# A change to a kernel

A Trainium2 kernel in raw Bass. Each change is traced through the code before it is run; then its result is given, and at the end why.

## The inputs

From the reference program:

~~~python
D_MODEL = 1024
BATCH = 1
SEQ = 512
DEPTH = 2
GRID_W = 64
CTX_LEN = 256
CHUNK = 128
A_HEADS = 4
A_HEAD_DIM = 128
A_W = A_HEADS * A_HEAD_DIM
B_GROUPS = 4
B_GROUP_DIM = 128
B_W = B_GROUPS * B_GROUP_DIM
AB_IN = 3 * A_W + 2 * B_W
AB_OUT = A_W + B_W
C_HEADS = 16
C_KV_HEADS = 4
C_GROUP = C_HEADS // C_KV_HEADS
C_HEAD_DIM = 64
C_Q_W = C_HEADS * C_HEAD_DIM
C_KV_W = C_KV_HEADS * C_HEAD_DIM
C_IN = 2 * C_Q_W + 2 * C_KV_W
WINDOW = 128
Q_BLOCK = 128
ROPE_BASE = 10000.0
NORM_EPS = 1e-6
NEG_INF = -1e30
N_EVEN = (DEPTH + 1) // 2
N_ODD = DEPTH // 2
DEPTH_2 = 1
N_META = 16
SSD_HEAD_DIM = 64
SSD_INNER = D_MODEL
SSD_HEADS = SSD_INNER // SSD_HEAD_DIM
SSD_GROUPS = 2
SSD_STATE = 128
SSD_CONV = 4
SB_HEAD_DIM = 64
SB_WIDTH = D_MODEL
SB_HEADS = SB_WIDTH // SB_HEAD_DIM
MIX_WIDTH = SSD_INNER + SB_WIDTH
D_FF = 256 * ((8 * D_MODEL // 3 + 255) // 256)
FFN_CONV = 3
EPS = 1e-6
XBC_WIDTH = SSD_INNER + 2 * SSD_GROUPS * SSD_STATE
OFF_Z = 0
OFF_XBC = OFF_Z + SSD_INNER
def setup_inputs(seed=0):
    out = dict(first_inputs(seed))
    for name, value in second_inputs(seed + 1).items():
        if name != "x":
            out[name + "_2"] = value
    return out
def setup_inputs(seed=0):
    import zlib
    import numpy as np
    out = dict(_drawn_inputs(seed))
    spreads = {}
    factors = {'ctx': 2.9,
     'norm_g': 5.743,
     'v_norm_g': 8.0,
     'spatial_b': 8.0,
     'sink_logit': 8.0,
     'ssd_conv_b_2': 6.845,
     'ffn_conv_b_2': 8.0}
    for name, (base, spread) in spreads.items():
        noise = np.random.default_rng([zlib.crc32(name.encode()), seed]).standard_normal(out[name].shape)
        drawn = base * np.exp(spread * noise) if base else spread * noise
        out[name] = __import__('jax').numpy.asarray(drawn.astype(out[name].dtype))
    for name, factor in factors.items():
        out[name] = (out[name] * factor).astype(out[name].dtype)
    return out
~~~

## The kernel

This version passes the check below. Parts that the changes do not touch are left out, as marked.

~~~python
from contextlib import ExitStack
import numpy as np
import concourse.bass as bass
from concourse import mybir
ALU = mybir.AluOpType
ACT = mybir.ActivationFunctionType
AX = mybir.AxisListType
F32 = mybir.dt.float32
F32R = mybir.dt.float32r
P = 128
D = 1024
KC = D // P
S = 512
# ... lines 14 to 18 left out
TP = PAD + T2
NT = TP // P
# ... lines 21 to 89 left out
def shape_constants():
# ... lines 91 to 95 left out
    before = np.where(r[None, :] < r[:, None], 0.0, NEG)
# ... lines 97 to 114 left out
    first, n = {}, 0
    for name, v in parts.items():
        first[name] = n
        n += v.shape[1]
    return np.ascontiguousarray(np.concatenate(list(parts.values()), 1).astype(np.float32)), first
CONST_FIRST = shape_constants()[1]
def two_blocks(nc, x, c, ctx, c_ctx, norm_g, ada_w, ada_b, w_in_ab, v_norm_g, spatial_w, spatial_b,
# ... lines 122 to 126 left out
    with stack:
# ... lines 128 to 147 left out
        before = sb("before", [P, P])
# ... lines 149 to 250 left out
        v_sb, sb_relu, sb_neg, sb_sum, sb_wT = plan(
            ("v_sb", [P, 2, NT, P]), ("sb_relu", [P, SB_BUFS, T2]), ("sb_neg", [P, SB_BUFS, T2]),
            ("sb_sum", [P, SB_BUFS, T2]), ("sb_wT", [P, SB_BUFS, NT, P]), start=mixer)
        q_odd, = plan(("q_odd", [P, 2, T2]), start=mixer + sum(
            size(shape) for shape in ([P, 2, NT, P], [P, SB_BUFS, T2], [P, SB_BUFS, T2], [P, SB_BUFS, T2], [P, SB_BUFS, NT, P])))
# ... lines 256 to 278 left out
        ps = stack.enter_context(nc.psum_tensor("ps", [P, 8 * 512], F32))
        def bank(b, n=1):
            return ps[:, 512 * b:512 * (b + n)]
# ... lines 282 to 285 left out
        names = """vec_in x_in ctx_in consts_in small_in dft_in vec_turned cols_ready cond_ready x_turned ctx_ready x_ready
# ... lines 287 to 292 left out
            chunk_e seg_ready seg_e ssd_operands ssd_y ssd_state ssd_used
# ... lines 294 to 309 left out
        def all_evacuated(eng, name):
            last = BLOCK0[name] + SLABS[name] // PER[name]
            eng.wait_ge(s_evac[0], 1 + (last + 1) // 2)
            eng.wait_ge(s_evac[1], 1 + last // 2)
# ... lines 314 to 374 left out
        SBU = [(0, 0)] + [(par, blk) for blk in range(1, NT) for par in range(2)]
        SBN = 2 * len(SBU)
        SB_PAIRS = 8
        SB_SKEW = 3
        def sb_unit(u):
            m, v = divmod(u, len(SBU))
            par, blk = SBU[v]
# ... lines 382 to 384 left out
        def sb_out(u):
            m, v = divmod(u, len(SBU))
            return NT * m + (v + 1) // 2
        def sb_outputs(u):
            return u % len(SBU) % 2 == 0
        def sb_out_now(u):
            v = u % len(SBU)
# ... lines 392 to 394 left out
        SB_TAKE = {0: (0, 2, -1), 4: (1, 0, 0), 7: (1, 1, 1), 9: (1, 2, 2), 13: (0, 0, 3), 16: (0, 1, 4)}
        def sb_norm(i):
            if isinstance(i, int) and i == 0:
                return {6: 0, 15: 1}
            if isinstance(i, int):
                return {}
            return {3: 0, 9: 1, 15: 2}
        def sb_norm_chunk(i, j):
            return j if isinstance(i, int) else 3 * i + (j - 1)
# ... lines 404 to 408 left out
        MIX_TAIL = range(len(SBU) + 2, SBN + SB_SKEW)
# ... lines 410 to 430 left out
        def sb_live(i, u):
            return u < SBN and not (u < 0 and isinstance(i, int) and i == 0)
        def sb_wait(eng, what, per, i, n):
            if not isinstance(i, int) or per * i + n > 0:
                eng.wait_ge(s[what], n + per * i)
        def sb_scored(u, last):
            return u < SBN or u == SBN and not last
        def sb_steps(last):
            return SBN + (SB_SKEW if last else 0)
# ... lines 440 to 445 left out
        def _(sp):
# ... lines 447 to 490 left out
            def stream(name, src, begin=0, end=None, beside=None):
                u = 2 if SLABS[name] % 2 == 0 else 1
                g0 = SLAB0[name]
                def load(i, j):
                    if not (isinstance(i, int) and g0 + j + u * i < 2):
                        sp.wait_ge(s["split"], g0 + j - 1 + u * i)
                    sp.dma_start(raw[:, (g0 + j) % 2, :, :], src(i, j)).then_inc(s_raw[(g0 + j) % 2], 16)
# ... lines 498 to 551 left out
            g0 = SLAB0["sb"]
            with sp.Fori(0, 4) as i:
                for j in range(6):
                    sp.wait_ge(s["split"], g0 + j - 1 + 6 * i)
                    c0 = (OFF_Q, OFF_K, OFF_V)[j % 3] + (j // 3) * P
                    sp.dma_start(raw[:, (g0 + j) % 2, :, :], cols_of(w_in_2)[:, :, bass.ds(i * 2 * P + c0, P)])\
                      .then_inc(s_raw[(g0 + j) % 2], 16)
            wo2 = w_out_2.rearrange("(h k p) n -> p h k n", h=2, p=P)
            g0 = SLAB0["wo_2"]
            for j, (h, k) in enumerate(MIX_SLABS):
                sp.wait_ge(s["split"], g0 + j - 1)
                sp.dma_start(raw[:, (g0 + j) % 2, :, :], wo2[:, h, :, k * P:(k + 1) * P])\
                  .then_inc(s_raw[(g0 + j) % 2], 16)
            g0 = SLAB0["up"]
            with sp.Fori(0, FC) as i:
                for h in range(2):
                    sp.wait_ge(s["split"], g0 + h - 1 + 2 * i)
                    sp.dma_start(raw[:, (g0 + h) % 2, :, :], cols_of(w_up_2)[:, :, bass.ds(i * P + h * FF, P)])\
                      .then_inc(s_raw[(g0 + h) % 2], 16)
            sp.dma_start(g_bc[:, :], ffn_post_g_2.partition_broadcast(P)).then_inc(s["g_in"], 16)
            wd = w_down_2.rearrange("(k p) n -> p k n", p=P)
            g0 = SLAB0["down"]
# ... lines 574 to 583 left out
        def _(pool):
# ... lines 585 to 638 left out
            g0 = SLAB0["sb"]
            g0z = SLAB0["z"]
            slab_pairs(SLAB0["wo_c"] // 2, g0z // 2)
            for g in range(g0z // 2 * 2, g0 + 1):
# ... lines 643 to 657 left out
            def ysb_square(m):
                pool.wait_ge(s["sb_y"], NT * (m + 1) + 1)
                gather_square(m, ysb[:, m, :], mix_sq[:, 1, :], s["ysb_sq"])
            for g in range(-2, 24):
                if g <= 0:
                    pool.wait_ge(s["ssd_operands"], (g0 + 3 + g - g0z - 3) // 2 + 1)
                if g >= 3 and g % 3 == 0:
                    pool.wait_ge(s["sb_d"], len(SBU) * (g // 3 - 1) + 8)
                slab((g0 + 3 + g) // 2, (g0 + 3 + g) % 2, True)
                if g == 0:
                    pool.wait_ge(s["ssd_used"], NT + 1)
# ... lines 669 to 677 left out
            last = SLAB0["down"]
            slab_pairs((g0 + 27) // 2, last // 2)
            if last % 2:
                slab(last // 2, 0, True)
            for k in DOWN_ORDER:
                g, slot = DOWN_AT[k], (last + k) % 2
                pool.wait_ge(s_raw[g % 2], 16 * (g // 2) + 16)
                if k < FC - DOWN_TAIL:
                    pool.wait_ge(s["slab_done"], last + k - 1)
# ... lines 687 to 698 left out
        def _(act):
# ... lines 700 to 972 left out
            g0, b0 = SLAB0["xbc"], BLOCK0["xbc"]
            def xbc_pair(i):
                for j in range(2):
                    conv_silu(2 * i + j - 2, j)
                    act.wait_ge(s["slab_done"], g0 + j + 1 + 2 * i)
# ... lines 978 to 992 left out
            for j in range(2):
                xbc_raw(2 + j)
            for j in range(2):
                conv_silu(j, j)
            with act.Fori(2, XC // 2) as i:
                xbc_pair(i)
            conv_silu(XC - 2, 0)
            act.wait_ge(s["dt_ready"], 1)
            nc.scalar.copy(dt_t[0:16, :], xbc[0:16, XC, 0:P]).then_inc(s["chunk_in"], 1)
            act.wait_ge(s["conv_done"], 2 * XC - 4)
            steps(nc.scalar.copy(xst[0][:, 0:XC - 2, :], xbc[:, 0:XC - 2, 0:P]))
            conv_silu(XC - 1, 1)
            act.wait_ge(s["conv_done"], 2 * XC - 2)
            steps.wait()
            nc.scalar.copy(xst[0][:, XC - 2:XC, :], xbc[:, XC - 2:XC, 0:P]).then_inc(s["chunk_in"], 1)
            g0z = SLAB0["z"]
            def take_z(n):
                act.wait_ge(s["slab_done"], g0z + n + 1)
                nc.scalar.copy(two(zs[:, n, PAD:TP]), halves(gemm_ps[0])).then_inc(s["z_evac"], 1)
            g0 = SLAB0["sb"]
            def take(m, kind, done):
                act.wait_ge(s["slab_done"], done)
                if kind == 0:
                    for half in range(2):
                        h = slice(HEAD * half, HEAD * half + HEAD)
                        ins = nc.scalar.activation(two(qs[m][h, half, :]), seg2(gemm_ps[0][h, :]), ACT.Copy,
                                                   scale=ATT_SCALE)
                else:
                    ins = nc.scalar.copy(two((ks, vs)[kind - 1][:, m, :]), seg2(gemm_ps[0]))
                ins.then_inc(s["sb_evac"], 1)
            def clear_other(m):
                for half in range(2):
                    h = slice(HEAD * (1 - half), HEAD * (2 - half))
                    nc.scalar.copy(qs[m][h, half, :], zeros[h, 0:1].to_broadcast([HEAD, T2]))
            def chunk_in(i, j):
                act.wait_ge(s["ssd_used"], max(j, 1) + 2 * i)
                back = bass.ds(i * 2 * P + j * P, P)
                nc.scalar.copy(xst[j % 2][:, :, :], xbc[:, 0:XC, back]).then_inc(s["chunk_in"], 1)
                nc.scalar.copy(dt_t[0:16, :], xbc[0:16, XC, back]).then_inc(s["chunk_in"], 1)
            def chunk(i, j, more):
                act.wait_ge(s["acs_sums"], j + 1 + 2 * i)
                nc.scalar.copy(acs[:, j % 2, :], bank(2)[:, 0:32]).then_inc(s["acs_in"], 1)
                for g in range(2):
                    act.wait_ge(s["chunk_acs"], 2 * j + g + 1 + 4 * i)
                    nc.scalar.activation(cexp[:, 8 * g:8 * g + 8, :].rearrange("p h l -> p (h l)"), bank(2, 2),
                                         ACT.Exp).then_inc(s["chunk_e"], 1)
                    if g == 0 and more:
# ... lines 1040 to 1047 stand in the diff
                    take(0, 1, g0 + 2)
                act.wait_ge(s["dec_in"], j + 1 + 2 * i)
                nc.scalar.activation(dec[:, :], acs[:, j % 2, :], ACT.Exp).then_inc(s["dec_ready"], 1)
                for g in range(2):
                    act.wait_ge(s["seg_ready"], 2 * j + g + 1 + 4 * i)
                    nc.scalar.activation(seg[:, 8 * g:8 * g + 8, :], seg[:, 8 * g:8 * g + 8, :], ACT.Exp)\
                      .then_inc(s["seg_e"], 1)
                if more and 2 * i + j < NT - 2:
                    take_z(2 * (2 * i + j) + 2)
            nc.scalar.preload_act_table_set("natural_log_exp_and_others")
            take_z(0)
            for t in range(NT):
# ... lines 1060 to 1068 stand in the diff
                act.wait_ge(s["sb_in"], SBN * i + u + 1)
                nc.scalar.activation(neg, neg, ACT.Exp).then_inc(s["sb_l"], 1)
                act.wait_ge(s["sb_l"], 2 * SBN * i + 2 * u + 1)
                nc.scalar.activation(neg, neg, ACT.Ln, bias=1.0).then_inc(s["sb_l"], 1)
            def sb_iteration(i, last):
                for u in range(sb_steps(last)):
                    if sb_live(i, u - 2):
                        m, par, blk, nq, q0, nk, buf = sb_unit(u - 2)
                        w_ps, a = sb_bank(u - 2), sb_tile(u - 2, 1)
                        sb_wait(act, "sb_o", 2 * NT, i, sb_out(u - 2 - SB_BUFS) + 1)
                        act.wait_ge(s["sb_wt"], SBN * i + u - 1)
                        ins = nc.scalar.copy(sb_wT[0:META, buf, 0, 0:nq], w_ps[0:META, 0:nq])
                        if blk:
                            ins = nc.scalar.copy(sb_wT[:, buf, 1:1 + blk, :].rearrange("p a n -> p (a n)"),
                                                 w_ps[:, a:a + blk * P])
                        ins.then_inc(s["sb_wc"], 1)
                    if last and u - 1 in MIX_TAIL:
                        done = (u - MIX_TAIL[0]) * MIX_STEP
                        if done % KC == 0:
                            take_early(done // KC - 1)
                    if u in sb_norm(i):
                        j = sb_norm(i)[u]
                        act.wait_ge(s["gated"], sb_norm_chunk(i, j) + 1)
                        act.sem_inc(s["gate"], 1)
                        nc.scalar.activation(ys_hi[:, bass.ds(sb_norm_chunk(i, j), 1), :],
                                             zs[:, bass.ds(sb_norm_chunk(i, j), 1), PAD:TP], ACT.Identity,
                                             scale=cols[:, 0, bass.ds(sb_norm_chunk(i, j) + COL["ssd_norm"], 1)])\
                          .then_inc(s["op_hi"], 1)
                    if sb_live(i, u - 1):
                        m, par, blk, nq, q0, nk, buf = sb_unit(u - 1)
# ... lines 1099 to 1109 stand in the diff
            def take_early(k):
                act.wait_ge(s["slab_done"], g0m + k + 1)
                if k == 0:
                    act.wait_ge(s["gated_sq"], KC)
                    act.wait_ge(s["op_ready"], OP_DONE["ssd"])
                take_mix(k, gemm_ps[0])
            sb_logs(0, 0)
            sb_iteration(0, False)
            with act.Fori(1, SB_PAIRS // 2 - 1) as i:
                sb_iteration(i, False)
            sb_iteration(SB_PAIRS // 2 - 1, True)
            nc.scalar.preload_act_table_set("sqrt_and_others")
            act.wait_ge(s["sb_y"], SB_PAIRS * NT + 1)
            nc.scalar.activation(sq2[:, 0, :], ysb[:, KC - 1, :], ACT.Square).then_inc(s["ysb_last"], 1)
            take_early(MIX_EARLY - 1)
            act.wait_ge(s["mix_scales"], 1)
            nc.scalar.activation(mix_n[:, 25:30], mix_n[:, 20:25], ACT.Sqrt).then_inc(s["mix_sqrt"], 1)
            norm_hi("sbn")
            k0 = NORMS["post"][0]
            for n, k in enumerate(MIX_ORDER):
                if k >= MIX_EARLY:
                    act.wait_ge(s["slab_done"], g0m + KC + n + 1)
                    take_mix(k, mix_ps(k))
                    act.wait_ge(s["mix_a"], k + 1)
                else:
                    act.wait_ge(s["mix_b"], k + 1)
                act.wait_ge(s["sq_used"], 8 * k0 + max(n - 1, 0))
                nc.scalar.activation(sq2[:, n % 2, CUT:T2], mixT[:, k, CUT:T2], ACT.Square).then_inc(s["sq"], 1)
            act.wait_ge(s["post_scales"], 1)
            nc.scalar.activation(stat[:, 0:NT], mix_n[:, 30:35], ACT.Sqrt).then_inc(s["std"], 1)
            k0 = NORMS["ffn"][0]
            def take_x_tok(k):
                act.wait_ge(s["x_tok_turned"], k + 1)
                nc.scalar.copy(x_tok[:, :, k * P:(k + 1) * P], tok4(X_TOK_PS)).then_inc(s["x_tok_taken"], 1)
            def ffn_hi(k):
                act.wait_ge(s["norm_done"], k + 1)
                nc.scalar.activation(u_hi[:, k, CUT:T2], xT[:, k, CUT:T2], ACT.Identity, scale=col("ffn_pre", k))\
                  .then_inc(s["op_hi"], 1)
            ffn_hi(0)
            ffn_hi(1)
            for k in range(KC):
                if k + 2 < KC:
                    ffn_hi(k + 2)
                if k:
                    take_x_tok(k - 1)
                act.wait_ge(s["sq_used"], 8 * k0 + max(k - 1, 0))
                nc.scalar.activation(sq3[:, k % 2, CUT:T2], xT[:, k, CUT:T2], ACT.Square).then_inc(s["sq"], 1)
# ... lines 1157 to 1160 left out
            g0, b0 = SLAB0["up"], BLOCK0["up"]
# ... lines 1162 to 1178 left out
        def _(dve):
# ... lines 1180 to 1596 left out
            def convolve(i, j):
# ... lines 1598 to 1600 left out
                if isinstance(i, int) and i < 2:
# ... lines 1602 to 1644 left out
            dve.sem_inc(s["ssd_used"], 1)
# ... lines 1646 to 1659 left out
            def chunk(i, j, more):
# ... lines 1661 to 1692 left out
                if more:
# ... lines 1694 to 1697 left out
                if not more:
                    ins.then_inc(s["ssd_used"], 1)
# ... lines 1700 to 1705 left out
                nc.vector.tensor_tensor(prev[:, :], prev[:, :], pair_ps[1][:, :], ALU.add).then_inc(s["ssd_used"], 1)
            chunk_start(0, 0)
            with dve.Fori(0, NT // 2) as i:
# ... lines 1709 to 1711 left out
                steps.end(NT // 2)
            chunk(NT // 2, 0, False)
            dve.wait_ge(s["ssd_used"], NT + 1)
            def sb_start(i, u):
                m, par, blk, nq, q0, nk, buf = sb_unit(u)
                neg, relu_u = (a[0:nq, buf, 0:nk] for a in (sb_neg, sb_relu))
                z_u = sb_bank(u)[0:nq, sb_key0(u):sb_key0(u) + nk]
                own, mask = (z_u[:, nk - P:nk], before) if blk else (z_u, before_meta)
                dve.wait_ge(s["sb_scores"], SBN * i + u + 1)
                steps(nc.vector.tensor_tensor(own, own, mask[0:nq, :], ALU.add))
                steps.wait()
                steps(nc.vector.tensor_scalar(relu_u, z_u, 0.0, None, ALU.max))
                steps.wait()
                nc.vector.scalar_tensor_tensor(neg, relu_u, -2.0, z_u, ALU.mult, ALU.add)\
                  .then_inc(s["sb_in"], 1)
            def sb_iteration(i, last):
                for u in range(sb_steps(last)):
                    if u - 1 in sb_norm(i):
                        j = sb_norm(i)[u - 1]
                        if not isinstance(i, int) or j:
                            dve.wait_ge(s["op_hi"], OP_DONE["pre"] + sb_norm_chunk(i, j) + 1)
                        else:
                            dve.wait_ge(s["op_hi"], OP_DONE["pre"] + 1)
                            dve.wait_ge(s["gated"], KC)
                        nc.vector.scalar_tensor_tensor(ys_lo[:, bass.ds(sb_norm_chunk(i, j), 1), :],
                                                       zs[:, bass.ds(sb_norm_chunk(i, j), 1), PAD:TP],
                                                       cols[:, 0, bass.ds(sb_norm_chunk(i, j) + COL["ssd_norm"], 1)],
                                                       ys_hi[:, bass.ds(sb_norm_chunk(i, j), 1), :].bitcast(F32),
                                                       ALU.mult, ALU.subtract)\
                          .then_inc(s["op_ready"], 1)
                    for w in sb_out_now(u - SB_SKEW) if sb_live(i, u - SB_SKEW) else ():
                        m, par, blk, nq, q0, nk, buf = sb_unit(w)
                        n = P if blk else META
                        h = sb_out(w)
                        dve.wait_ge(s["sb_o"], 2 * NT * i + h + 1)
                        o = sb_bank(w)[:, 0:n].unsqueeze(1)
                        nc.vector.tensor_copy(ysb[:, bass.ds(2 * i + m, 1), q0:q0 + n], o).then_inc(s["sb_y"], 1)
                    if sb_live(i, u - 1):
                        m, par, blk, nq, q0, nk, buf = sb_unit(u - 1)
                        relu, neg, total = (a[0:nq, buf, :] for a in (sb_relu, sb_neg, sb_sum))
                        z_ps = sb_bank(u - 1)[0:nq, sb_key0(u - 1):sb_key0(u - 1) + nk]
                        sb_wait(dve, "sb_wt", SBN, i, u - SB_BUFS)
                        dve.wait_ge(s["sb_l"], 2 * SBN * i + 2 * u)
                        steps(nc.vector.tensor_tensor_scan(total[:, nk - 1::-1], relu[:, nk - 1::-1],
                                                           neg[:, nk - 1::-1], 0.0, ALU.add, ALU.add))
                        steps.wait()
                        nc.vector.tensor_tensor(total[:, 0:nk], z_ps, total[:, 0:nk], ALU.subtract)\
                          .then_inc(s["sb_d"], 1)
                    if u % len(SBU) == 1 and u < SBN:
                        m = u // len(SBU)
                        dve.wait_ge(s["sb_vt"], 2 * i + m + 1)
                        steps(nc.vector.tensor_copy(v_sb[0:META, m, 0, :], gemm_ps[0][0:META, 0:P]))
                        steps(nc.vector.tensor_copy(v_sb[:, m, 1:NT, :].rearrange("p t n -> p (t n)"),
                                                    gemm_ps[0][:, P:NT * P]))
                        steps.wait()
# ... lines 1767 to 1775 stand in the diff
                sb_iteration(i, False)
                steps.end(SB_PAIRS // 2 - 2)
            sb_iteration(SB_PAIRS // 2 - 1, True)
            dve.wait_ge(s["mix_sums"], 1)
            sums = pair_ps[1]
            steps(nc.vector.tensor_scalar(mix_n[:, 0:10], sums[:, 0:10], 1.0 / D, EPS, ALU.mult, ALU.add))
            steps.wait()
            steps(nc.vector.reciprocal(mix_n[:, 10:15], mix_n[:, 5:10]))
            steps.wait()
            nc.vector.tensor_tensor(mix_n[:, 20:25], mix_n[:, 0:5], mix_n[:, 10:15], ALU.mult).then_inc(s["mix_scales"], 1)
            steps(nc.vector.tensor_scalar(mix_n[:, 15:20], mix_n[:, 0:5], EPS, None, ALU.mult))
            dve.wait_ge(s["mix_rows"], 1)
            dve.wait_ge(s["slab_done"], SLAB0["wo_2"])
            norm_operand("sbn")
            def add_normed(name, operand=None):
                _, _, _, _, hp = NORMS[name]
                norm_rstd(name)
                for k in range(KC + 2):
                    if k < KC:
                        src, c0, n, gain, _ = norm_sources(name, k)[0]
                        if k >= 3:
                            dve.wait_ge(s["norm_done"], k - 2)
                        nc.vector.scalar_tensor_tensor(hp[:, k % 3, c0:c0 + n], src, gain, rstd_rows(name, c0, n),
                                                       ALU.mult, ALU.mult).then_inc(s["normed"], 1)
                    if 1 <= k <= KC:
                        dve.wait_ge(s["normed"], k)
                        nc.vector.tensor_tensor(xT[:, k - 1, CUT:T2], xT[:, k - 1, CUT:T2], hp[:, (k - 1) % 3, CUT:T2],
                                                ALU.add)\
                          .then_inc(s["norm_done"], 1)
                    if operand and 2 <= k:
                        operand(k - 2)
            def ffn_lo(k):
                dve.wait_ge(s["op_hi"], OP_DONE["sbn"] + k + 1)
                nc.vector.scalar_tensor_tensor(u_lo[:, k, CUT:T2], xT[:, k, CUT:T2], col("ffn_pre", k),
                                               u_hi[:, k, CUT:T2].bitcast(F32), ALU.mult, ALU.subtract).then_inc(s["op_ready"], 1)
            clear_sum("post")
            for n, k in enumerate(MIX_ORDER):
                if k < MIX_EARLY:
                    dve.wait_ge(s["slab_done"], SLAB0["wo_2"] + KC + n + 1)
                    nc.vector.tensor_tensor(two(mixT[:, k, CUT:T2]), two(mixT[:, k, CUT:T2]), seg3(mix_ps(k)), ALU.add)\
                      .then_inc(s["mix_b"], 1)
                add_squares("post", n, n % 2)
            dve.wait_ge(s["ssq"], NORMS["post"][0] + 1)
            nc.vector.scalar_tensor_tensor(mix_n[:, 30:35], pair_ps[1][:, 0:NT], 1.0 / D, mix_n[:, 15:20],
                                           ALU.mult, ALU.add).then_inc(s["post_scales"], 1)
            add_normed("post", ffn_lo)
# ... lines 1822 to 1824 left out
            g0, b0 = SLAB0["up"], BLOCK0["up"]
            with dve.Fori(0, FC) as i:
# ... lines 1827 to 1829 left out
                dve.wait_ge(s["slab_done"], g0 + 1 + 2 * i)
# ... lines 1831 to 1846 left out
                dve.wait_ge(s["slab_done"], g0 + 2 + 2 * i)
# ... lines 1848 to 1874 left out
        def _(pe):
# ... lines 1876 to 1892 left out
            def products(o, hi, lo, w_h, w_l, kn, k0, segs, first, last, slab_end=True, ready=None, rest=None, each=None,
                         of="op_ready", order=None):
                for at_, k in enumerate(order or range(kn)):
# ... lines 1896 to 1899 left out
                    a, z = first and at_ == 0, last and at_ == kn - 1
# ... lines 1901 to 1912 left out
            def gemm(name, hi, lo, segs, ready=None, cuts=((0, KC),), beside=None, odd_segs=None, each=None):
                per, g0, b0 = PER[name], SLAB0[name], BLOCK0[name]
                n = SLABS[name] // per
                u = 2 if n % 2 == 0 else 1
                def body(i, ready=None):
                    for jb in range(u):
                        b = b0 + jb
                        pe.wait_ge(s_evac[b % 2], 1 + b // 2 + (i if u == 2 else 0))
                        for h, (k0, kn) in enumerate(cuts):
                            j = jb * per + h
                            slot = (g0 + j) % 2
                            pe.wait_ge(s["split_half"], g0 + j + 1 + u * per * i)
                            products(gemm_ps[b % 2], hi, lo, w_hi[:, slot, :, :], w_lo[:, slot, :, :], kn, k0,
                                     odd_segs if odd_segs and jb else segs,
                                     h == 0, h == per - 1, ready=ready if jb == 0 else None,
                                     rest=g0 + j + 1 + u * per * i,
# ... lines 1929 to 1935 left out
            def keep_busy(o, n):
                for _ in range(n):
                    mm(o[:, 0:P], zeros[:, :], zeros[:, :], start=True, stop=True)
# ... lines 1939 to 2185 left out
            def values(st):
# ... lines 2187 to 2189 left out
                last = len(tiles) - 1
# ... lines 2191 to 2194 left out
                for b in range(last + 1):
                    for par in range(2):
                        ins = mm(att_out(st)[HEAD * par:HEAD * par + HEAD, :], v_st[:, g % 2, tiles[b], :],
                                 pT[:, (2 * st + par) % PT_BUFS, b * P:(b + 1) * P], start=(b == 0), stop=(b == last))
                        if b == last:
                            ins.then_inc(s["att_out"], 1)
            for st in range(NS + 2):
                if st == 1:
                    all_evacuated(pe, "gc")
                    keep_busy(bank(0), 6)
# ... lines 2205 to 2244 left out
            for n in range(2, XBC_EARLY + 1):
                xbc_slab(n, xp_hi, xp_lo)
            for n in range(XBC_EARLY + 1, XC + 1):
                xbc_slab(n, xn_hi, xn_lo, ready=OP_DONE["y1"] if n == XBC_EARLY + 1 else None)
            all_evacuated(pe, "xbc")
            def slab_chunk(slot, k):
                products(gemm_ps[0], xn_hi, xn_lo, w_hi[:, slot, k:k + 1, :], w_lo[:, slot, k:k + 1, :], 1, k,
                         SEG_2, k == 0, k == KC - 1, k == KC - 1)
            g0z = SLAB0["z"]
            def z_chunks(t, j, k0, k1):
                for k in range(k0, k1):
                    if k == 0:
                        pe.wait_ge(s["split"], g0z + j + 1 + 2 * t)
                        pe.wait_ge(s["z_evac"], j + 1 + 2 * t)
                    slab_chunk((g0z + j) % 2, k)
            z_chunks(0, 0, 0, KC)
            H = 16
            def first_chunks(g, k0, k1):
                for k in range(k0, k1):
                    if k == 0:
                        pe.wait_ge(s["split"], SLAB0["sb"] + 3 + g + 1)
                        pe.wait_ge(s["sb_evac"], 3 + g)
                    slab_chunk((SLAB0["sb"] + 3 + g) % 2, k)
            def chunk_turn(i, j):
                pe.wait_ge(s["chunk_in"], 2 * j + 2 + 4 * i)
                for k in range(KC):
                    nc.tensor.transpose(bank(2, 2)[:, k * P:(k + 1) * P], xst[j % 2][:, k, :], ident[:, :])
                for g in range(2):
                    nc.tensor.transpose(pair_ps[1][:, g * P:(g + 1) * P], xst[j % 2][:, KC + g, :], ident[:, :])
                nc.tensor.transpose(pair_ps[1][:, 2 * P:3 * P], dt_t[:, :], ident[:, :])\
                    .then_inc(s["chunk_turned"], 1)
            def chunk(i, j, more):
                xst_t, xdt_t, t = xst[j % 2], xdt[j % 2], 2 * i + j
                pe.wait_ge(s["chunk_scaled"], j + 1 + 2 * i)
                mm(bank(2)[:, 0:H], tri[:, :], adt[:, :], start=True, stop=True)
                mm(bank(2)[:, H:2 * H], ones[:, :], adt[:, :], start=True, stop=True).then_inc(s["acs_sums"], 1)
                def rows(g):
                    for h in range(8):
                        ins = nc.tensor.transpose(bank(2, 2)[:, h * P:(h + 1) * P],
                                                  acs[:, j % 2, 8 * g + h:8 * g + h + 1].to_broadcast([P, P]),
                                                  ident[:, :])
                    ins.then_inc(s["chunk_acs"], 1)
                def beside(k0, k1):
                    if more:
                        z_chunks(t, 1, k0, k1)
                    else:
                        first_chunks(-2, k0, k1)
                if more:
                    beside(0, 1)
                pe.wait_ge(s["acs_in"], j + 1 + 2 * i)
                rows(0)
                if more:
                    beside(1, 2)
                pe.wait_ge(s["ssd_used"], j + 1 + 2 * i)
                for c in range(2):
# ... lines 2300 to 2305 stand in the diff
                beside(5, KC)
                if not more:
                    first_chunks(-1, 0, KC)
                else:
                    pe.wait_ge(s["seg_sub"], 2 * j + 2 + 4 * i)
                    chunk_turn(i, j + 1)
                    z_chunks(t, 2, 0, KC)
                pe.wait_ge(s["ssd_operands"], j + 1 + 2 * i)
                for h in range(H):
                    o = pair_ps[0][HEAD * (h % 2):HEAD * (h % 2) + HEAD, (h // 2) * P:(h // 2 + 1) * P]
                    mm(o, xdt_t[:, h * HEAD:(h + 1) * HEAD], seg[:, h, :], start=True, stop=False)
                    ins = mm(o, prev[:, h * HEAD:(h + 1) * HEAD], cexp[:, h, :], start=False, stop=True)
                ins.then_inc(s["ssd_y"], 1)
                if not more:
                    return
                pe.wait_ge(s["chunk_b"], j + 2 + 2 * i)
                for g in range(2):
                    ins = mm(pair_ps[1][:, g * S:(g + 1) * S], b_tok[:, j % 2, g * P:(g + 1) * P],
                             xdd[:, g * S:(g + 1) * S], start=True, stop=True)
                ins.then_inc(s["ssd_state"], 1)
            chunk_turn(0, 0)
            keep_busy(bank(4), 9)
            with pe.Fori(0, NT // 2) as i:
                for j in range(2):
                    chunk(i, j, True)
            chunk(NT // 2, 0, False)
            g0 = SLAB0["sb"]
            def sb_chunk(i, g, k):
                if k == 0:
                    pe.wait_ge(s["split"], g0 + 3 + g + 1 + 6 * i)
                    if g % 3:
                        pe.wait_ge(s["sb_evac"], 3 + g + 6 * i)
# ... lines 2338 to 2344 stand in the diff
                held = [w + u // SBN * SBN for w in SB_HELD[u % SBN]]
                outputs = [w for w in held if sb_outputs(w)]
                turned = [w for w in held if not sb_outputs(w)]
                if outputs:
                    sb_wait(pe, "sb_y", 2 * NT, i, sb_out(outputs[-1]) + 2)
                if turned:
                    sb_wait(pe, "sb_wc", SBN, i, turned[-1] + 1)
                z_ps = sb_bank(u)
                if blk == 0:
                    pe.sem_inc(s["gate"], 1)
                    for half in range(2):
                        ins = mm(z_ps[32 * half:32 * half + 32, 0:META], qs[m % 2][:, half, 0:32],
                                 ks[:, m % 2, 0:META], start=True, stop=True)
                else:
                    q_u = qs[m % 2][:, par, q0:q0 + nq]
                    if SB_BANKS[u % SBN][1] == 1:
                        ins = mm(z_ps[:, 0:nk], q_u, ks[:, m % 2, 0:nk], start=True, stop=True)
                    else:
                        mm(z_ps[:, S - META:S], q_u, ks[:, m % 2, 0:META], start=True, stop=True)
                        ins = mm(z_ps[:, S:S + blk * P], q_u, ks[:, m % 2, META:nk], start=True, stop=True)
                ins.then_inc(s["sb_scores"], 1)
            g0m = SLAB0["wo_2"]
            def mix_products(n, k0, k1):
                h, k = MIX_SLABS[n]
                o = gemm_ps[0] if n < MIX_EARLY else mix_ps(k)
                if k0 == 0:
                    pe.wait_ge(s["split"], g0m + n + 1)
                hi, lo = ((ys_hi, ys_lo), (xn_hi, xn_lo))[h]
                slot = (g0m + n) % 2
                products(o, hi, lo, w_hi[:, slot, k0:k1, :], w_lo[:, slot, k0:k1, :], k1 - k0, k0, SEG_3,
                         k0 == 0 and (h == 0 or k < MIX_EARLY), k1 == KC and (h == 1 or k < MIX_EARLY), k1 == KC,
                         ready=OP_DONE["ssd"] if n == KC else None)
            def mix_early(c, n):
                for c in range(c, c + n):
                    if c == 0:
                        pe.wait_ge(s["sb_v"], SB_PAIRS)
                        pe.wait_ge(s["op_ready"], OP_DONE["ssd"])
                    elif c % KC == 0:
                        pe.wait_ge(s["mix_a"], c // KC)
                    mix_products(c // KC, c % KC, c % KC + 1)
            def sb_iteration(i, last):
                first = isinstance(i, int) and i == 0
                chunk = 0 if first else -4
                for u in range(sb_steps(last)):
                    chunks = SB_CHUNKS.get(u, 0) if u <= len(SBU) or not last else 0
                    if first and u == 0:
# ... lines 2391 to 2396 stand in the diff
                            chunk += 1
                        if j == 0 and sb_scored(u + 1, last):
                            sb_scores(i, u + 1)
                    if tail:
                        mix_early(early, MIX_STEP // 2)
                    if u % len(SBU) == 1 and u < SBN:
                        m = u // len(SBU)
                        pe.wait_ge(s["sb_evac"], 3 * m + 3 + 6 * i)
                        for t in range(NT):
                            n, c0 = (META, 0) if t == 0 else (P, META + (t - 1) * P)
# ... lines 2407 to 2412 stand in the diff
                        pe.wait_ge(s["sb_wr"], SBN * i + u)
                        if blk == 0:
                            pe.sem_inc(s["gate"], 1)
                        for t in range(blk + 1):
                            n, c0 = (META, 0) if t == 0 else (P, META + (t - 1) * P)
                            at_ = sb_tile(u - 1, t)
                            ins = nc.tensor.transpose(o[0:n, at_:at_ + nq], sb_sum[0:nq, buf, c0:c0 + n],
                                                      ident[0:nq, 0:nq])
                        ins.then_inc(s["sb_wt"], 1)
                    if tail:
                        mix_early(early + MIX_STEP // 2, MIX_STEP // 2)
                    for w in sb_out_now(u - 2) if sb_live(i, u - 2) else ():
                        m, par, blk, nq, q0, nk, buf = sb_unit(w)
                        o = sb_bank(w)
                        pe.wait_ge(s["sb_wc"], SBN * i + w + 1)
                        if blk == 0:
                            pe.wait_ge(s["sb_v"], 2 * i + m + 1)
                            pe.sem_inc(s["gate"], 1)
                        if blk == 0:
                            for half in range(2):
                                h = slice(HEAD * half, HEAD * half + HEAD)
                                ins = mm(o[h, 0:META], v_sb[:, m % 2, 0, h],
                                         sb_wT[:, buf, 0, 32 * half:32 * half + META], start=True, stop=True)
                        else:
                            for t in range(blk + 1):
                                for half in range(2):
                                    h = slice(HEAD * half, HEAD * half + HEAD)
                                    wb = (buf + half - 1) % SB_BUFS
                                    ins = mm(o[h, 0:P], v_sb[:, m % 2, t, h], sb_wT[:, wb, t, 0:nq],
# ... lines 2442 to 2447 stand in the diff
            sb_iteration(SB_PAIRS // 2 - 1, True)
            pe.wait_ge(s["sb_y"], SB_PAIRS * NT + 1)
            sums = pair_ps[1]
            def mix_sum(c, src):
                for t, (c0, n) in enumerate(TILES_3):
                    ins = mm(sums[0:n, c + t:c + t + 1], src[:, c0:c0 + n], ones[:, 0:1], start=False, stop=True,
                             skip_group_check=True)
                return ins
            mm(sums[:, 0:2 * NT], zeros[:, :], zeros[:, 0:2 * NT], start=True, stop=True)
            pe.wait_ge(s["gated_sq"], KC)
            mix_sum(0, mix_sq[:, 0, :])
            pe.wait_ge(s["ysb_sq"], KC - 1)
            mix_sum(NT, mix_sq[:, 1, :])
            pe.wait_ge(s["ysb_last"], 1)
            mix_sum(NT, sq2[:, 0, :]).then_inc(s["mix_sums"], 1)
            mix_products(5, 0, KC)
            pe.wait_ge(s["mix_sqrt"], 1)
            for t, (c0, n) in enumerate(TILES_3):
                ins = mm(rstd_rows("sbn", c0, n), mix_n[0:n, 25 + t:26 + t].to_broadcast([n, P]), ident[0:n, 0:n],
                         start=True, stop=True)
            ins.then_inc(s["mix_rows"], 1)
            pe.wait_ge(s["mix_a"], MIX_EARLY)
            mix_products(6, 0, KC)
            mix_products(7, 0, KC)
            for n, k in enumerate(MIX_ORDER):
                if k < MIX_EARLY:
                    if k < 2:
                        pe.wait_ge(s["mix_a"], 6 + k)
                    else:
                        pe.wait_ge(s["mix_b"], k - 1)
                mix_products(KC + n, 0, KC)
            pe.wait_ge(s["mix_a"], KC)
            keep_busy(bank(4), 9)
            sums_end("post")
            keep_busy(bank(0), 3)
            sums_rows("post")
            keep_busy(bank(0), 18)
            def turn_x_tok(k):
                if k:
                    pe.wait_ge(s["x_tok_taken"], k)
                for t in range(S // P):
                    ins = nc.tensor.transpose(X_TOK_PS[:, t * P:(t + 1) * P],
                                              xT[:, k, META + t * P:META + (t + 1) * P], ident[:, :])
                ins.then_inc(s["x_tok_turned"], 1)
            def ffn_sums(k):
                k0, _, _, sq, _ = NORMS["ffn"]
                pe.wait_ge(s["sq"], 8 * k0 + k + 1)
# ... lines 2495 to 2571 left out
~~~

## The check

Each version is built for the chip and then run in the instruction-level simulator with its race detector on. The run must end, and the outputs must be finite and agree with the reference within bounds. A version can fail by a data race, a semaphore race, a deadlock, NaN or inf, wrong values, a read of memory that it has not written, or a refusal by the build. The simulator fills memory that was never written with NaN and refuses most reads of bytes that still belong to an earlier tile. The race detector takes semaphore waits and drains, with what follows from them, as order. Queue order serves between TensorE's matmuls and transposes, except in the row-tile case below; on another engine it does not order a compute instruction's write after an earlier compute instruction's read, whatever the distance. It also counts as data races, when nothing orders them, two engines on one PSUM bank and 32-partition quadrant, reads included; two matmuls from different row tiles of one tiling mode into one bank and quadrant; and two Pool instructions in which different Q7 cores both read or both write the same 16 partitions, the cores being counted from each operand's start partition. A wait on an engine's compute instruction covers its earlier compute instructions. Most reads of SBUF or PSUM bytes last written under another tensor's name are refused, padding included.

## Change 1, to the kernel above

~~~diff
--- before.py
+++ after.py
@@ -1040,8 +1040,8 @@
                         chunk_in(i, j + 1)
                     elif g == 0:
                         act.wait_ge(s["ssd_used"], NT)
+                        take(0, 0, g0 + 1)
                         clear_other(0)
-                        take(0, 0, g0 + 1)
                 if more:
                     take_z(2 * (2 * i + j) + 1)
                 else:
@@ -1060,9 +1060,8 @@
                 chunk(t // 2, t % 2, t < NT - 1)
             act.wait_ge(s["z_evac"], KC + 1)
             nc.scalar.activation(zs[:, :, PAD:TP], zs[:, :, PAD:TP], ACT.Silu).then_inc(s["z_silu"], 1)
+            take(0, 2, g0 + 3)
             nc.scalar.preload_act_table_set("natural_log_exp_and_others")
-            act.wait_ge(s["ssd_used"], NT + 1)
-            clear_other(1)
             def sb_logs(i, u):
                 m, par, blk, nq, q0, nk, buf = sb_unit(u)
                 neg = sb_neg[0:nq, buf, 0:nk]
@@ -1099,11 +1098,15 @@
                         total = sb_sum[0:nq, buf, 0:nk]
                         act.wait_ge(s["sb_d"], SBN * i + u)
                         nc.scalar.activation(total, total, ACT.Exp).then_inc(s["sb_wr"], 1)
-                    if u in SB_TAKE and (u <= len(SBU) or not last):
+                    first = isinstance(i, int) and i == 0
+                    if u in SB_TAKE and (u <= len(SBU) or not last) and not (first and u == 0):
                         m, kind, g = SB_TAKE[u]
                         take(m, kind, g0 + 3 + g + 1 + 6 * i)
                     if sb_scored(u + 1, last):
                         sb_logs(i, u + 1)
+                    if first and u == 1:
+                        act.wait_ge(s["ssd_used"], NT + 1)
+                        clear_other(1)
             g0m = SLAB0["wo_2"]
             def take_mix(k, src):
                 nc.scalar.copy(two(mixT[:, k, CUT:T2]), seg3(src)).then_inc(s["mix_a"], 1)
@@ -1767,9 +1770,9 @@
                         dve.sem_inc(s["sb_v"], 1)
                     if sb_scored(u + 1, last):
                         sb_start(i, u + 1)
+            sb_start(0, 0)
             steps(nc.vector.memset(v_sb[:, :, 0, :], 0.0))
             steps(nc.vector.memset(sb_wT[:, :, 0, :], 0.0))
-            sb_start(0, 0)
             sb_iteration(0, False)
             with dve.Fori(1, SB_PAIRS // 2 - 1) as i:
                 steps.begin(i - 1, 2 * (2 + 3 * len(SBU)))
@@ -2300,6 +2303,8 @@
                     ins = mm(pair_ps[1][:, S + P + c * P:S + 2 * P + c * P], xst_t[:, KC + c, :],
                              xst_t[:, KC + 2 + c, :], start=True, stop=True)
                 ins.then_inc(s["chunk_sums"], 1)
+                if not more:
+                    keep_busy(bank(4), 4)
                 beside(2 if more else 0, 5)
                 pe.wait_ge(s["seg_sub"], 2 * j + 1 + 4 * i)
                 rows(1)
@@ -2338,7 +2343,6 @@
                     else:
                         pe.wait_ge(s["sb_v"], 1 + g // 3 + 2 * i)
                 slab_chunk((g0 + 3 + g) % 2, k)
-            pe.wait_ge(s["ssd_used"], NT + 1)
             def sb_scores(i, u):
                 m, par, blk, nq, q0, nk, buf = sb_unit(u)
                 pe.wait_ge(s["sb_evac"], 3 * m + 2 + 6 * i)
@@ -2391,6 +2395,8 @@
                         chunks = 0
                     tail = last and u in MIX_TAIL
                     early = (u - MIX_TAIL[0]) * MIX_STEP
+                    if first and u == 1:
+                        pe.wait_ge(s["ssd_used"], NT + 1)
                     for j in range(max(chunks, 1)):
                         if j < chunks:
                             sb_chunk(i, chunk // KC, chunk % KC)
@@ -2407,6 +2413,8 @@
                             ins = nc.tensor.transpose(gemm_ps[0][0:n, t * P:(t + 1) * P], vs[:, m, c0:c0 + n],
                                                       ident[:, :])
                         ins.then_inc(s["sb_vt"], 1)
+                    if first and u == 1:
+                        keep_busy(bank(7), 6)
                     if sb_live(i, u - 1):
                         m, par, blk, nq, q0, nk, buf = sb_unit(u - 1)
                         o = sb_bank(u - 1)
@@ -2442,6 +2450,7 @@
                                              start=(t == 0), stop=(t == blk))
                         ins.then_inc(s["sb_o"], 1)
             sb_scores(0, 0)
+            keep_busy(bank(7), 4)
             sb_iteration(0, False)
             with pe.Fori(1, SB_PAIRS // 2 - 1) as i:
                 sb_iteration(i, False)
~~~

### Trace

1. Hunks in order.
- ACT last chunk: `take(0, 0, g0 + 1)` now precedes `clear_other(0)`; qs[0], `sb_evac`.
- ACT after Silu: `take(0, 2, g0 + 3)` added; the `ssd_used` wait and `clear_other(1)` removed.
- ACT `sb_iteration`: the u = 0 take is skipped when `first`; the NT + 1 wait and `clear_other(1)` come at u = 1.
- DVE: `sb_start(0, 0)` moves ahead of the memsets of v_sb and sb_wT.
- PE last chunk: `keep_busy(bank(4), 4)` after `chunk_sums`.
- PE: the NT + 1 wait moves from before `sb_scores(0, 0)` to u = 1.
- PE: `keep_busy(bank(7), 6)` at u = 1, and `keep_busy(bank(7), 4)` after `sb_scores(0, 0)`.

2. Sizes. The SBU units and `gemm_ps[0][:, P:NT * P]` fit NT = 5, as does z having 8 slabs: z_chunks runs slab 0, then two per t for t = 0..3, reaching index 8, which is sb slab 0. len(SBU) = 9 and SBN = 18.

3. Can the scores see an uncleared qs[0]? ACT now issues take(0,0) (`sb_evac` 1), clear_other(0), then take(0,1) (`sb_evac` 2). PE reads qs[0] after `wait_ge(s["sb_evac"], 3 * m + 2 + 6 * i)`, which is 2. The increment to 2 belongs to a later ACT instruction, and a wait on it covers the clear. The take and the clear write opposite partition halves for each `half`, so neither overwrites the other. `first_chunks(-2)` needs only `sb_evac` 1, when gemm_ps[0] has been read. That order holds.

4. Is take(0,2) early or counted twice? `SB_TAKE[0]` is (0, 2, -1), whose threshold in trip 0 was g0 + 3 - 1 + 1 = g0 + 3, the new argument. The slab is `first_chunks(-1)`, which needs `sb_evac` 2, supplied by take(0,1) in ACT's last chunk. Increment 3 then comes from take(0,2), and the skip `not (first and u == 0)` removes the old one. A middle trip has a loop register for i, so `first` is False and the take stays. In the last trip, i = 3, it also stays. The next increment is u = 4, value 4, matching `sb_chunk` with g = 1 waiting for 4. PE's transposes of vs wait for 3. The counts agree.

5. Does vs[0] overlay an SSD buffer still live? The write no longer follows ACT's NT + 1 wait. The printed plan at `mixer` lists v_sb, sb_relu, sb_neg, sb_sum, sb_wT and q_odd; vs is not among them. ks and vs are handled as a pair in `take`, and ks is already written before NT + 1. The placement of vs is in left-out lines, but nothing printed puts it over SSD data.

6. Is qs[1] still cleared safely? q_odd lies in the mixer overlay, so it needs NT + 1, and the wait travelled with the clear. ACT reaches it at u = 1, before take(1,0) at u = 4. The first m = 1 score waits for `sb_evac` 5, and increments 4 and 5 are both later ACT instructions than the clear. DVE posts NT + 1 before its own score work, so ACT cannot stall there for ever.

7. ACT has lost its NT + 1 wait before `sb_logs(0, 0)`. Could it write sb_neg over live SSD bytes? It waits for `sb_in`, posted by DVE's `sb_start`, itself after `dve.wait_ge(s["ssd_used"], NT + 1)`. sb_sum is written after `sb_d`, likewise. The chain closes this.

8. DVE memsets. sb_wT is first filled by ACT after `sb_wt`, which follows `sb_wr`, then `sb_d`, a DVE instruction after the memsets. DVE's own v_sb copy at u = 1 follows `steps.wait()` calls in sb_start(0,1) and in the scan step, which cover the memset writes. PE reads v_sb only after `sb_v`. The number of `steps` calls before `steps.begin` is unchanged: two memsets and two from sb_start. No gap appears.

9. `keep_busy(bank(4), 4)`. Is DVE still reading y of chunk 3 from pair_ps[0]? PE has passed `wait_ge(s["ssd_used"], j + 1 + 2 * i)` = 5 with i = 2, j = 0. The count 5 is the initial 1 plus four prev additions, the fourth being chunk 3's on the same DVE queue. The zero products finish as start/stop groups; the chunk's y products then restart with `start=True`. The Trainium skill says matmuls complete in program order, and both use full 128-row operands.

10. PE's delayed wait. Between the last `ssd_y` and u = 1 PE now issues scores(0,0), bank 7 fillers and scores(0,1). What may still be read?
- Banks 2 and 3: DVE's use precedes `ssd_operands`; ACT's `chunk_e` reads precede take(0,1), covered by `sb_evac` 2.
- pair_ps[1]: the last chunk has no state product; its sums feed the operands, ahead of `ssd_operands`.
- pair_ps[0]: DVE reads y until it posts NT + 1 = 6. A score there would be a bank conflict.

11. Which banks do units 0 and 1 use? `SB_BANKS` is left out. Unit 0 has 16 keys and unit 1 has 144, so each fits one bank. Unit 2 is scored inside u = 1, after the new wait, so only units 0 and 1 are exposed. An allocation rising from bank 2 gives 2 and 3 to them and 4 to unit 2, which fits the wait's position, but this is not printed.

12. Bank 7 fillers. The first set runs after `ssd_operands`, when the printed pair_ps[1] uses are over. The second runs after NT + 1, with units 0 to 2 in flight; all three are single-bank units early in the rotation. A clash needs one of them in bank 7, or a late pair_ps[1] read in the hidden DVE chunk lines. Nothing printed shows either.

13. Deadlock. PE's u = 1 wait depends on DVE reading y after `ssd_y`, already issued. DVE needs `sb_scores` only after posting NT + 1. No cycle forms.

14. Weighing: semaphore counts, clears and overlays close. The riskiest access is the score of units 0 and 1 while DVE may still read y in banks 4 and 5; the u = 1 `pe.wait_ge(s["ssd_used"], NT + 1)` stands before unit 2, and the two earlier units rest on the hidden bank table. The forecast is a pass, with a bank conflict as the alternative.

Verdict before the run: it passes the check (chance of passing: 80 in 100).

### Result

The version passed the check. It also gave the right result on a Trainium2 chip.

## Why change 1 passed

A near version failed with a data race:

~~~text
PsumBankConflict: PSUM bank conflict (core 0): DVE READ(ps) and the earlier PE WRITE(ps) both use PSUM bank 4, partitions 0-31, and nothing orders them: the earlier instruction is PE instruction #4836 and engine DVE is only synchronized with PE instructions through #4830.
Prior Instruction I-12086 :  PE Matmult out=[dt.float32@ps_set+2048:[[4096, 128], [1, 128]]] in=[dt.float32@zeros_63_set:[[128, 128], [1, 128]], dt.float32@zeros_63_set:[[128, 128], [1, 128]]] start_tensor_calc=True stop_tensor_calc=True tile_size=(128, 128) tile_position=(0, 0) 
[cut]
~~~

From that version to this one:

~~~diff
--- before.py
+++ after.py
@@ -2295,6 +2295,4 @@
                 if more:
                     beside(0, 1)
-                else:
-                    keep_busy(bank(4), 2)
                 pe.wait_ge(s["acs_in"], j + 1 + 2 * i)
                 rows(0)
~~~

The easiest place to break was the new PE filler in the last chunk, `keep_busy(bank(4), 4)`. PE must not write bank 4 while DVE still reads the previous chunk's result there. It stands after `ins.then_inc(s["chunk_sums"], 1)`, so PE has already passed `pe.wait_ge(s["ssd_used"], j + 1 + 2 * i)`. With i = 2, j = 0 the threshold is 5: the initial `dve.sem_inc(s["ssd_used"], 1)` plus the four `prev` additions. The fourth is chunk 3's, and a wait on it covers DVE's earlier instructions.

The near version also had `keep_busy(bank(4), 2)` before `rows(0)`, ahead of that wait. Its message names a `zeros` by `zeros` matmul, PE #4836, at `ps_set+2048` (bank 4), against a DVE read ordered after PE only through #4830. The reader is likely chunk 3's y read from `pair_ps[0]`; the message does not name its source line. Removing those two lines removed the conflict.

The rule, that two engines on one bank and quadrant need an order, comes from the check and the PSUM page of the Trainium skill.

The trace in hindsight. The forecast was right. Step 9 decided it: it put the bank 4 filler behind threshold 5 and counted 1 + 4 correctly. Steps 5, 11 and 12 rested on left-out lines: the placement of `vs`, `SB_BANKS`, and the DVE chunk's reads. Step 9 also assumed that `pair_ps[0]` covers bank 4, and step 14 that it covers banks 4 and 5; the message confirms only that DVE reads bank 4. Step 14 ranked the scores of units 0 and 1 above the fillers, yet the near version broke at a filler. The pass settles for the checker the doubts over the early scores, the bank 7 fillers and the `vs` write; the correct result on the chip agrees, without proving that the bank table is as guessed.

To carry over. When filler matmuls are added to a PE stream, find the last engine still reading the target bank and check that a PE wait covering that read stands before the filler, not merely before the next real matmul into the bank.
